# A change to a kernel

A Trainium2 kernel in raw Bass. Each change is traced through the code before it is run; then its result is given, and at the end why.

## The inputs

From the reference program:

~~~python
D_MODEL = 1024
BATCH = 1
SEQ = 128
DEPTH = 1
DEC_BATCH = 1
DEC_SEQ = 512
PAST_LEN = 128
GRID_W = 64
N_HEADS = 8
QK_DIM = 64
V_DIM = 2 * QK_DIM
QK_COLS = N_HEADS * 2 * QK_DIM
V_COLS = N_HEADS * V_DIM
AXIS_DIM = QK_DIM // 2
ROPE_BASE = 10000.0
CONV_W = D_MODEL
CONV_K = 3
N_GROUPS = 4
EXPERTS_PER_GROUP = 4
N_EXPERTS = N_GROUPS * EXPERTS_PER_GROUP
TOP_K = 2
D_EXPERT = 512
Q_BLOCK = 128
IN_COLS = 3 * CONV_W + 2 * QK_COLS + V_COLS + 2 * D_MODEL
EPS = 1e-6
kernel_name = "hybrid_diffusion_conv_diffattn_hmoe_step"
_drawn_inputs = setup_inputs
def setup_inputs(seed: int = 0) -> dict:
    key = jax.random.key(seed)
    ks = jax.random.split(key, 32)
    f32 = jnp.float32
    def nrm(k, shape, scale=1.0):
        return jax.random.normal(k, shape, f32) * scale
    d = D_MODEL
    return {
        "x_prompt": nrm(ks[0], (BATCH, SEQ, d)),
        "x_sample": nrm(ks[1], (DEC_BATCH, DEC_SEQ, d)),
        "cache_k": nrm(ks[2], (DEC_BATCH, DEPTH, PAST_LEN, N_HEADS, 2, QK_DIM)),
        "cache_v": nrm(ks[3], (DEC_BATCH, DEPTH, PAST_LEN, N_HEADS, V_DIM)),
        "c": nrm(ks[4], (DEC_BATCH, d)),
        "c_ctx": nrm(ks[5], (d,)),
        "w_ada": nrm(ks[6], (DEPTH, d, 6 * d), d ** -0.5),
        "b_ada": nrm(ks[7], (DEPTH, 6 * d), 0.02),
        "norm1_g": 1.0 + nrm(ks[8], (DEPTH, d), 0.02),
        "w_in": nrm(ks[9], (DEPTH, d, IN_COLS), d ** -0.5),
        "conv_w": nrm(ks[10], (DEPTH, CONV_K, CONV_W), CONV_K ** -0.5),
        "w_conv_out": nrm(ks[11], (DEPTH, CONV_W, d), CONV_W ** -0.5),
        "q_norm_g": 1.0 + nrm(ks[12], (DEPTH, QK_DIM), 0.02),
        "k_norm_g": 1.0 + nrm(ks[13], (DEPTH, QK_DIM), 0.02),
        "lambda_q1": nrm(ks[14], (DEPTH, QK_DIM), 0.1),
        "lambda_k1": nrm(ks[15], (DEPTH, QK_DIM), 0.1),
        "lambda_q2": nrm(ks[16], (DEPTH, QK_DIM), 0.1),
        "lambda_k2": nrm(ks[17], (DEPTH, QK_DIM), 0.1),
        "subln_g": 1.0 + nrm(ks[18], (DEPTH, V_DIM), 0.02),
        "w_attn_out": nrm(ks[19], (DEPTH, V_COLS, d), V_COLS ** -0.5),
        "w_o": nrm(ks[20], (DEPTH, d, d), d ** -0.5),
        "norm2_g": 1.0 + nrm(ks[21], (DEPTH, d), 0.02),
        "w_grp": nrm(ks[22], (DEPTH, d, N_GROUPS), d ** -0.5),
        "b_grp": nrm(ks[23], (DEPTH, N_GROUPS), 0.01),
        "w_exp": nrm(ks[24], (DEPTH, d, N_EXPERTS), d ** -0.5),
        "b_exp": nrm(ks[25], (DEPTH, N_EXPERTS), 0.01),
        "w1": nrm(ks[26], (DEPTH, N_EXPERTS, d, D_EXPERT), d ** -0.5),
        "w3": nrm(ks[27], (DEPTH, N_EXPERTS, d, D_EXPERT), d ** -0.5),
        "w2": nrm(ks[28], (DEPTH, N_EXPERTS, D_EXPERT, d), D_EXPERT ** -0.5),
    }
def setup_inputs(seed=0):
    import zlib
    import numpy as np
    out = dict(_drawn_inputs(seed))
    spreads = {}
    factors = {'q_norm_g': 6.288,
     'k_norm_g': 2.826,
     'lambda_q1': 8.0,
     'lambda_q2': 4.457,
     'lambda_k2': 3.253,
     'subln_g': 13.319,
     'b_grp': 15.51,
     'b_exp': 14.283,
     'cache_k': 8.0,
     'cache_v': 8.0,
     'norm2_g': 3.943}
    for name, (base, spread) in spreads.items():
        noise = np.random.default_rng([zlib.crc32(name.encode()), seed]).standard_normal(out[name].shape)
        drawn = base * np.exp(spread * noise) if base else spread * noise
        out[name] = __import__('jax').numpy.asarray(drawn.astype(out[name].dtype))
    for name, factor in factors.items():
        out[name] = (out[name] * factor).astype(out[name].dtype)
    return out
~~~

## The kernel

This version passes the check below. Parts that the changes do not touch are left out, as marked.

~~~python
import math
from contextlib import ExitStack
import numpy as np
import concourse.bass as bass
from concourse import mybir
P = 128
D = 1024
N_LAT = 512
N_CTX = 128
T = N_LAT + N_CTX
NT = T // P
CTX = NT - 1
KT = D // P
HEADS = 8
QK = 64
# ... lines 16 to 20 left out
EXPERTS = 16
EGROUPS = 4
FF = 512
SLOTS = 128
SLOT_BITS = 7
CHUNKS = T // SLOTS
CH = 4096
PAIR_ROWS = 1024
PAIRS_ALL = 2 * PAIR_ROWS
# ... lines 30 to 41 left out
ROWS = sum(n for _, n in ROW.values())
# ... lines 43 to 52 left out
def psum_jobs():
# ... lines 54 to 86 left out
    last = NT - 1
    jobs += [("rank", last - 1, "dve"), ("x2T", 2 * last + 1, "act"), ("logitT", last, "act"), ("route", last, "dve"), ("rank", last, "dve")]
    return jobs + [("count", 0, "dve")]
JOBS = psum_jobs()
INDEX = {(kind, n): j for j, (kind, n, _) in enumerate(JOBS)}
EMPTIED = []
_count = {"dve": 0, "act": 0}
for _, _, _who in JOBS:
    _count[_who] += 1
    EMPTIED.append((_who, _count[_who]))
# ... lines 97 to 102 stand in the diff
    if kind == "ada":
        return INDEX[name]
    if kind == "o":
        return INDEX[("wo", 2 * NT - 2 + n)]
    if kind in ("conv", "attn"):
        return INDEX[({"conv": "cv", "attn": "at"}[kind], 4 * n + 3)]
# ... lines 109 to 114 left out
def build(nc, io):
    f32, i32, u32 = mybir.dt.float32, mybir.dt.int32, mybir.dt.uint32
    ALU, ACT, AX = mybir.AluOpType, mybir.ActivationFunctionType, mybir.AxisListType.X
    mult, add, sub = ALU.mult, ALU.add, ALU.subtract
    with ExitStack() as ctx:
        def sb(name, cols, dt=f32, rows=P):
            return ctx.enter_context(nc.sbuf_tensor(name, [rows, cols], dt))
        def sem(name):
            return ctx.enter_context(nc.semaphore(name))
        ring = sb("weight_ring", W_SLOTS * CH)
        x_sb = sb("x", NT * D)
        cols = sb("cols", COLS)
        rows = sb("rows", ROWS)
        mod = sb("mod", 96)
        rwts = sb("router_weights", KT * 20)
        ident = sb("ident", P)
# ... lines 131 to 137 stand in the diff
        chunk_of = sb("chunk_of", 2 * NT, u32)
        ropeC = sb("ropeC", 2 * 4 * 64)
        ropeS = sb("ropeS", 2 * 4 * 64)
        eps = sb("eps", 1)
        neglam = sb("neglam", 8)
        qkstat = sb("qkstat", 2 * 16)
        sm = sb("softmax_stats", 4 * 8)
        ostat = sb("ostat", 2 * NT * HEADS)
# ... lines 146 to 156 stand in the diff
        pair_vals = sb("pair_values", 2 * NT)
        meta = sb("expert_counts", 48, i32)
        arena = sb("arena", 10240 + 17408)
        Z = 10240
        def at(off, n, rows_=P):
            return arena[0:rows_, off:off + n]
        hT = at(0, KT * T).rearrange("p (k t) -> p k t", k=KT)
        o_tok = at(5120, NT * D).rearrange("p (i n) -> p i n", i=NT)
        qT = at(Z, 2560).rearrange("p (h t) -> p h t", h=GROUP_HEADS)
        kT = at(Z + 2560, 3072).rearrange("p (h t) -> p h t", h=GROUP_HEADS)
        v_sb = at(Z + 5632, 3072).rearrange("p (i n) -> p i n", i=NT + 1)
# ... lines 168 to 173 stand in the diff
        kc = at(Z + 16896, 512)
        ropet = at(Z + 8704, 512)
        xn = at(5120, NT * D).rearrange("p (i n) -> p i n", i=NT)
        rowpackT = at(Z, P, 64)
        oT = at(Z, KT * T).rearrange("p (k t) -> p k t", k=KT)
        uT = at(Z + 5120, KT * T).rearrange("p (k t) -> p k t", k=KT)
        mixT = at(5120, KT * T).rearrange("p (k t) -> p k t", k=KT)
        PADW = T + 4
# ... lines 182 to 190 left out
        h2 = at(Z + 5120, NT * D).rearrange("p (i n) -> p i n", i=NT)
        x2T = at(Z, KT * T).rearrange("p (i k t) -> p i k t", i=NT, k=KT)
# ... lines 193 to 196 left out
        g_less, g_exp = at(Z + 15352, 4 * NT), at(Z + 15372, 4 * NT)
        e_less, e_exp = at(Z + 15392, NT), at(Z + 15397, NT)
        sums = at(Z + 15402, 2 * NT)
# ... lines 200 to 207 stand in the diff
        hh = at(Z + 512, 512)
        hhT = at(Z + 1024, 512).rearrange("p (k s) -> p k s", k=4)
        acc_lat = [at(Z + 1536 + 1024 * b, 1024) for b in range(2)]
        acc_ctx = [at(Z + 8192 + 1024 * b, 1024) for b in range(2)]
        gated = at(Z + 7168, 1024)
        gate2 = at(Z + 5120, 2048).rearrange("p (v n) -> p v n", v=2)
        slot = [ring[:, CH * s:CH * (s + 1)] for s in range(W_SLOTS)]
        gu_slot = [slot[2], slot[3], slot[0], slot[1]]
# ... lines 216 to 227 stand in the diff
            return w[:, 512 * n:512 * (n + 1)].rearrange("(k p) n -> p k n", p=P)
        def up_src(w, e):
            return w[e].rearrange("(k p) n -> p k n", p=P)
        def down_src(e):
            return io["w2"][e].rearrange("(k p) n -> p k n", p=P)
# ... lines 233 to 238 left out
        s_emptied = {"dve": sem("emptied_by_dve"), "act": sem("emptied_by_act")}
        s_pool, s_dve, s_act = sem("pool_steps"), sem("dve_steps"), sem("act_steps")
        s_const = sem("constants_made")
# ... lines 242 to 257 left out
        s_x2ss, s_x2sum, s_x2sd, s_h2, s_h2out = sem("x2_squares"), sem("x2_sums"), sem("x2_sqrt"), sem("h2_ready"), sem("h2_stored")
# ... lines 259 to 261 left out
        s_slot = sem("slot_tokens_ready")
        s_xg = [sem(f"tokens_gathered{b}") for b in range(XG)]
        s_T, s_xgT, s_gu, s_sg, s_hh, s_HT, s_hhT, s_d = (sem(n) for n in (
# ... lines 265 to 273 stand in the diff
        s_ofx, s_ofw, s_ofy, s_ofst = sem("more_tokens_gathered"), sem("more_weights_loaded"), sem("more_rows_put"), sem("more_rows_confirmed")
        s_outx = sem("x2_stored")
        block = ctx.enter_context(nc.Block())
        def emptied(eng, j):
            who, count = EMPTIED[j]
            eng.wait_ge(s_emptied[who], count)
        def job_done(eng, kind, n):
            eng.wait_ge(s_job, INDEX[(kind, n)] + 1)
        def job_psum(kind, n):
            return pair[INDEX[(kind, n)] % PAIRS]
        def more_chunks(eng, body):
            eng.wait_ge(s_meta, 1)
            total = eng.value_load(meta[0:1, 32:33], min_val=0, max_val=EXPERTS * CHUNKS)
            with eng.If(total > 0):
                with eng.Fori(0, EXPERTS) as e:
                    count = eng.value_load(meta[0:1, bass.ds(e, 1)], min_val=0, max_val=T)
                    base = eng.value_load(meta[0:1, bass.ds(e + 16, 1)], min_val=0, max_val=EXPERTS * CHUNKS)
                    with eng.Fori(1, CHUNKS) as c:
                        with eng.If(count > c * SLOTS):
                            body(e, c, base + c - 1)
        @block.sync
        def _(sp):
            sp.dma_start(cols[:, :], io["cols"]).then_inc(s_cols, 16)
            sp.dma_start(rows[:, :], io["rows"].to_broadcast([P, ROWS])).then_inc(s_rows, 16)
            def load_chunk(n):
                if n >= W_SLOTS:
                    sp.wait_ge(s_job, last_use(CHUNK_LIST[n - W_SLOTS]) + 1)
                sp.dma_start(slot[n % W_SLOTS].rearrange("p (k n) -> p k n", k=KT), chunk_src(CHUNK_LIST[n])).then_inc(s_w[n % W_SLOTS], 16)
            load_chunk(0)
            sp.dma_start(x_sb[:, 0:4 * D].rearrange("p (i n) -> p i n", i=4), io["x_sample"].rearrange("(i p) n -> p i n", p=P)).then_inc(s_x, 16)
            sp.dma_start(x_sb[:, 4 * D:], io["x_prompt"]).then_inc(s_x, 16)
            for n in range(1, 4):
                load_chunk(n)
            sp.dma_start(ropet, io["rope"]).then_inc(s_rope, 16)
            sp.dma_start(rwts[:, :], io["w_route"]).then_inc(s_rwts, 16)
            for n in range(4, 24):
                load_chunk(n)
            sp.wait_ge(s_rowsT, 1)
            sp.dma_start(rows_dram, rowpackT[:, :]).then_inc(s_rowsout, 16)
            sp.wait_ge(s_rowsout, 16)
            for n in range(24, 30):
                load_chunk(n)
            def mod_row(dst, r):
                return sp.dma_start(dst, rows_dram[8 * r:8 * (r + 1), :].rearrange("a b -> (a b)").unsqueeze(0).to_broadcast([P, D]))
            emptied(sp, INDEX[("cb", KT - 1)])
# ... lines 319 to 322 left out
            job_done(sp, "at", KT - 1)
            for s in range(2):
                for v in range(2):
                    mod_row(mod2[:, s, v, :], 2 * (s + 1) + v).then_inc(s_m2rows, 16)
            def load_gate_up(e, b):
                for j, w in enumerate((io["w1"], io["w3"])):
# ... lines 329 to 357 stand in the diff
                    sp.dma_start(gu_slot[j].rearrange("p (k n) -> p k n", k=KT), up_src(w, e)).then_inc(s_ofw, 16)
                sp.dma_start(down[0].rearrange("p (k n) -> p k n", k=4), down_src(e)).then_inc(s_ofw, 16)
            more_chunks(sp, more)
            job = sp.value_load(meta[0:1, 32:33], min_val=0, max_val=EXPERTS * CHUNKS)
            sp.wait_ge(s_outx, 16 * NT)
            sp.wait_ge(s_put, 32 * EXPERTS)
            with sp.If(job > 0):
                sp.wait_ge(s_ofst, job)
                sp.sem_inc(s_ofst, 1)
            sp.wait_ge(s_nk, 16 * GROUPS)
            sp.wait_ge(s_nv, 16 * GROUPS)
        @block.gpsimd
        def _(pool):
            steps = [0]
            def link(ins):
                steps[0] += 1
                ins.then_inc(s_pool, 1)
                pool.wait_ge(s_pool, steps[0])
            nc.gpsimd.memset(ones[:, :], 1.0).then_inc(s_const, 1)
            link(nc.gpsimd.memset(ident[:, :], 0.0))
            nc.gpsimd.affine_select(out=ident[:, :], in_=ident[:, :], compare_op=ALU.not_equal, fill=1.0, base=0,
                                    pattern=[[-1, P]], channel_multiplier=1).then_inc(s_const, 1)
# ... lines 380 to 387 stand in the diff
                which, i = divmod(zz, NT)
                b = z % 2
                if zz == 0:
# ... lines 391 to 393 left out
                    pool.dma_start(kc, io["cache_k"][:, GW * g:GW * (g + 1)]).then_inc(s_kc[g], 16)
                    pool.dma_start(v_sb[:, 4, :], io["cache_v"][:, GW * g:GW * (g + 1)]).then_inc(s_vc[g], 16)
                pool.wait_ge(s_zn, z + 1)
                if z >= 2:
                    job_done(pool, "qkT", z - 2)
                if z == 11:
                    pool.wait_ge(s_nk, 16)
                if i == CTX:
# ... lines 402 to 404 left out
                    if which == 1:
                        pool.wait_ge(s_zr, z + 1)
                        pool.dma_start(io["new_k"][:, GW * g:GW * (g + 1)], qk_r[b]).then_inc(s_nk, 16)
                    continue
                src = qk_n[b].rearrange("p (s x a f) -> p s x a f", s=8, x=2, a=2)
                dst = qk_r[b].rearrange("p (s x a f) -> p s x a f", s=8, x=2, a=2)
                sin = ropeS[:, 256 * which + 64 * i:256 * which + 64 * (i + 1)].rearrange("p (x a f) -> p x a f", x=2, a=2)
                nc.gpsimd.tensor_tensor(dst[:, :, :, 0, :], src[:, :, :, 1, :], sin[:, :, 0, :].unsqueeze(1).to_broadcast([P, 8, 2, 16]), mult)
                link(nc.gpsimd.tensor_tensor(dst[:, :, :, 1, :], src[:, :, :, 0, :], sin[:, :, 1, :].unsqueeze(1).to_broadcast([P, 8, 2, 16]), mult))
                pool.wait_ge(s_m1, z + 1 - (z // 5))
# ... lines 415 to 423 stand in the diff
                nc.gpsimd.indirect_dma_start(acc_ctx[b], None, io["y_prompt"], bass.IndirectOffsetOnAxis(ap=ctx_, axis=0),
                                             bounds_check=N_CTX - 1, oob_is_err=False).then_inc(signal, 16)
            def put_lat(b, lat, signal):
                nc.gpsimd.indirect_dma_start(io["y_sample"], bass.IndirectOffsetOnAxis(ap=lat, axis=0), acc_lat[b], None,
                                             bounds_check=N_LAT - 1, oob_is_err=False).then_inc(signal, 16)
            def put_ctx(b, ctx_, signal):
                nc.gpsimd.indirect_dma_start(io["y_prompt"], bass.IndirectOffsetOnAxis(ap=ctx_, axis=0), acc_ctx[b], None,
# ... lines 431 to 471 stand in the diff
                put_lat(0, idxc[:, 2:3], s_ofy)
                put_ctx(0, idxc[:, 3:4], s_ofy)
# ... lines 474 to 477 left out
        def _(act):
            A = nc.scalar.activation
            def evict(kind, n, out, in_, func=ACT.Copy):
                job_done(act, kind, n)
                return A(out, in_, func).then_inc(s_emptied["act"], 1)
            def ada_copy(n):
                if n >= 2:
                    job_done(act, "adaT", n - 2)
                evict("ada", n, ada_rows[n % 2][:, :], job_psum("ada", n)[0:2, 0:512])
# ... lines 487 to 489 left out
            for i in range(NT):
                A(xn[:, i, :], x_sb[:, D * i:D * (i + 1)], ACT.Square, accum_out=stat[:, i:i + 1]).then_inc(s_xss, 1)
            act.wait_ge(s_xss, NT)
            act.wait_ge(s_const, 4)
            A(stat[:, NT:2 * NT], stat[:, 0:NT], ACT.Sqrt, bias=eps[:, :], scale=1.0 / D).then_inc(s_xsd, 1)
            act.wait_ge(s_xrs, 1)
            for i in range(NT):
                A(xn[:, i, :], x_sb[:, D * i:D * (i + 1)], ACT.Copy, scale=stat[:, 2 * NT + i:2 * NT + i + 1]).then_inc(s_xn, 1)
# ... lines 498 to 500 left out
            for k in range(1, KT, 2):
# ... lines 502 to 505 left out
                last.then_inc(s_emptied["act"], 1)
            act.wait_ge(s_lamx, 1)
            A(neglam[:, 2:4], neglam[:, 0:2], ACT.Exp).then_inc(s_lame, 1)
            def qk_stats(z):
# ... lines 510 to 513 left out
                A(qk_s[b], job_psum("qk", z)[:, 0:512], ACT.Square).then_inc(s_sq, 1)
                act.wait_ge(s_ss, z + 1)
                A(qkstat[:, 16 * b + 8:16 * b + 16], qkstat[:, 16 * b:16 * b + 8], ACT.Sqrt, bias=eps[:, :], scale=1.0 / QK).then_inc(s_sd, 1)
            def qkT_copy(z):
# ... lines 518 to 520 left out
                if which == 0:
                    dst = qT[:, :, P * i:P * (i + 1)]
                else:
                    off = P * i if i < CTX else KEYS
                    dst = kT[:, :, off:off + P]
                evict("qkT", z, dst, src)
            for g in range(GROUPS):
# ... lines 528 to 544 left out
                act.dma_start(io["new_v"][:, GW * g:GW * (g + 1)], v_sb[:, 5, :]).then_inc(s_nv, 16)
                def probs_T(n):
# ... lines 547 to 551 left out
                    A(aT[n % 2][:, 0:w], psum[:, 3072:3072 + w], ACT.Copy).then_inc(s_aT, 1)
# ... lines 553 to 570 left out
            act.wait_ge(s_emptied["act"], EMPTIED[INDEX[("rowsT", 0)]][1])
# ... lines 572 to 580 left out
            for j in range(2 * NT):
                i, half = divmod(j, 2)
                job_done(act, "oT", j)
                A(oT[:, 4 * half:4 * half + 4, P * i:P * (i + 1)], job_psum("oT", j)[:, 0:512].rearrange("p (h t) -> p h t", h=4),
                  ACT.Copy, scale=rowpack[:, 0:1]).then_inc(s_emptied["act"], 1)
            for n in range(KT):
                if n >= 1:
                    emptied(act, INDEX[("cv", n - 1)])
                evict("gc", n, t_gc, job_psum("gc", n)[:, 0:T], ACT.Sigmoid)
                if n >= 1:
                    emptied(act, INDEX[("at", n - 1)])
                evict("ga", n, t_ga, job_psum("ga", n)[:, 0:T], ACT.Sigmoid)
            for j in range(2 * NT):
                i, half = divmod(j, 2)
                act.wait_ge(s_x2, j + 1)
                A(h2[:, i, 512 * half:512 * (half + 1)], x_sb[:, D * i + 512 * half:D * i + 512 * (half + 1)], ACT.Square,
                  accum_out=stat[:, j:j + 1]).then_inc(s_x2ss, 1)
                evict("x2T", j, x2T[:, i, 4 * half:4 * half + 4, :], job_psum("x2T", j)[:, 0:512].rearrange("p (k t) -> p k t", k=4))
                if half:
                    act.wait_ge(s_x2sum, i + 1)
                    A(stat[:, 3 * NT + i:3 * NT + i + 1], stat[:, 2 * NT + i:2 * NT + i + 1], ACT.Sqrt, bias=eps[:, :],
                      scale=1.0 / D).then_inc(s_x2sd, 1)
                    evict("logitT", i, logitT[i % 2], job_psum("logitT", i)[0:20, 0:P])
            act.wait_ge(s_h2, NT)
            act.dma_start(h2_dram[P * CTX:P * NT, :], h2[:, CTX, :]).then_inc(s_h2out, 16)
# ... lines 606 to 616 stand in the diff
            def gate(k):
                act.wait_ge(s_gu, k + 1)
                A(sg, psum[:, 1024:1536], ACT.Silu).then_inc(s_sg, 1)
            def hidden_T(k):
                act.wait_ge(s_HT, k + 1)
                A(hhT.rearrange("p k s -> p (k s)"), psum[:, 2048:2560], ACT.Copy).then_inc(s_hhT, 1)
            tokens_T(0)
            gate(0)
            tokens_T(1)
            hidden_T(0)
            with act.Fori(1, EXPERTS - 1) as e:
                gate(e)
                tokens_T(e + 1)
# ... lines 630 to 632 left out
            def more(e, c, k):
                tokens_T(k + EXPERTS)
# ... lines 635 to 638 left out
        def _(dve):
            V = nc.vector
            steps = [0]
            def link(ins):
                steps[0] += 1
                ins.then_inc(s_dve, 1)
                dve.wait_ge(s_dve, steps[0])
            V.memset(eps[:, :], EPS).then_inc(s_const, 1)
            dve.wait_ge(s_xsd, 1)
            V.reciprocal(stat[:, 2 * NT:3 * NT], stat[:, NT:2 * NT]).then_inc(s_xrs, 1)
            def ada_copy(n):
                job_done(dve, "adaT", n)
                V.tensor_tensor(mod[:, 8 * n:8 * n + 8].rearrange("p (n v) -> p n v", v=2),
                                job_psum("adaT", n)[:, 0:8].rearrange("p (n v) -> p n v", v=2),
                                col("b_ada")[:, 4 * n:4 * n + 4].unsqueeze(2).to_broadcast([P, 4, 2]), add).then_inc(s_emptied["dve"], 1)
# ... lines 654 to 659 left out
            for k in range(0, KT, 2):
# ... lines 661 to 664 left out
                last.then_inc(s_emptied["dve"], 1)
# ... lines 666 to 668 left out
            V.reduce_sum(neglam[:, 0:2], qk_s[0][:, 0:128].rearrange("p (a n) -> p a n", a=2), axis=AX).then_inc(s_lamx, 1)
# ... lines 670 to 686 left out
            def qk_norm(z):
# ... lines 688 to 692 left out
                V.reduce_sum(ss, qk_s[b].rearrange("p (s d) -> p s d", d=QK), axis=AX).then_inc(s_ss, 1)
# ... lines 694 to 699 left out
                ins.then_inc(s_emptied["dve"], 1)
# ... lines 701 to 707 left out
            for g in range(GROUPS):
# ... lines 709 to 728 left out
                for m in range(items + 3):
# ... lines 730 to 732 left out
                    if m < items:
# ... lines 734 to 739 left out
                        V.reduce_max(st[:, 0:2], S2, axis=AX, negate=True).then_inc(s_max, 1)
# ... lines 741 to 758 left out
            V.tensor_tensor(r_bias.rearrange("p (v n) -> p v n", v=2), job_psum("rbias", 0)[:, 0:40].rearrange("p (v n) -> p v n", v=2),
                            row("b_route").unsqueeze(1).to_broadcast([P, 2, 20]), add).then_inc(s_emptied["dve"], 1)
# ... lines 761 to 784 left out
            for n in range(KT):
# ... lines 786 to 790 left out
                V.tensor_tensor(t_m[b][:, N_LAT + 3:T + 3], ps[:, N_LAT:T], t_cc[b][:, N_LAT:T], mult).then_inc(s_emptied["dve"], 1)
# ... lines 792 to 798 left out
                V.tensor_tensor(uT[:, n, N_LAT:T], ps[:, N_LAT:T], t_cv[b][:, N_LAT + 2:T + 2], mult).then_inc(s_emptied["dve"], 1)
            for n in range(KT):
                emptied(dve, INDEX[("gc", n)])
                job_done(dve, "cv", n)
                V.tensor_tensor(mixT[:, n, :], job_psum("cv", n)[:, 0:T], t_gc, mult).then_inc(s_emptied["dve"], 1)
# ... lines 804 to 807 left out
                V.tensor_tensor(t_at, job_psum("at", n)[:, 0:T], t_ga, mult).then_inc(s_emptied["dve"], 1)
# ... lines 809 to 815 left out
            def residual(j):
# ... lines 817 to 820 left out
                V.tensor_tensor(t_wo, job_psum("wo", j)[:, 0:512], gate1[:, int(i == CTX), 512 * n:512 * (n + 1)],
                                mult).then_inc(s_emptied["dve"], 1)
# ... lines 823 to 837 left out
            def h2_shifted(i):
                V.tensor_tensor(h2[:, i, :], h2[:, i, :], mod2[:, 1, int(i == CTX), :], add).then_inc(s_h2, 1)
# ... lines 840 to 845 left out
            def tile_ranks(i):
                return rt[i][:, 64:66]
            def tile_places(i):
                return rt[i][:, 66:68]
            def choose(i):
# ... lines 851 to 856 left out
                V.scalar_tensor_tensor(out=logit, in0=job_psum("route", i)[:, 0:20], scalar=rstd(i), in1=r_bias[:, 20 * v:20 * (v + 1)],
                                       op0=mult, op1=add).then_inc(s_emptied["dve"], 1)
# ... lines 859 to 880 left out
                link(V.reduce_sum(tile_places(i), rt[i][:, 68:100].rearrange("p (j e) -> p j e", j=2), axis=AX))
                last = V.tensor_tensor(e_less[:, i:i + 1], m2, m1, sub)
                if i == CTX:
                    last.then_inc(s_rexp_in, 1)
            def places(i):
                job_done(dve, "rank", i)
                work = rt[i][:, 68:100].rearrange("p (j e) -> p j e", j=2)
                V.tensor_tensor(work, tile_masks(i), job_psum("rank", i)[:, 0:16].unsqueeze(1).to_broadcast([P, 2, 16]),
                                mult).then_inc(s_emptied["dve"], 1)
                emptied(dve, INDEX[("rank", i)])
                link(V.reduce_sum(tile_ranks(i), work, axis=AX))
                mine = chunk_of[:, 2 * i:2 * i + 2]
                link(V.tensor_copy(mine, tile_ranks(i)))
                link(V.tensor_scalar(mine, mine, SLOT_BITS, None, ALU.logical_shift_right))
                V.scalar_tensor_tensor(out=tile_places(i), in0=mine, scalar=1.0, in1=tile_places(i), op0=mult, op1=add)
                link(V.scalar_tensor_tensor(out=tile_ranks(i), in0=mine, scalar=-float(SLOTS), in1=tile_ranks(i), op0=mult, op1=add))
# ... lines 897 to 903 stand in the diff
            for j in range(1, 2 * NT):
                residual(j - 1)
# ... lines 906 to 919 left out
            places(NT - 1)
            dve.wait_ge(s_table, NT)
            V.tensor_scalar(idxp[:, :], table_psum, float(PAIRS_ALL), None, add).then_inc(s_pairs, 1)
            dve.wait_ge(s_pairs, 1)
            V.tensor_scalar(idx[:, :], idxp[:, :], PAIR_ROWS - 1, None, ALU.bitwise_and).then_inc(s_slot, 1)
            link(V.tensor_scalar(idx_lat[:, :], idxp[:, :], PAIRS_ALL + PAIR_ROWS - 1, None, ALU.bitwise_and))
            V.tensor_scalar(idx_ctx[:, :], idx_lat[:, :], N_LAT, None, ALU.bitwise_xor)
            dve.wait_ge(s_slot, 1)
            V.tensor_scalar(is_ctx[:, :], idx[:, :], float(N_LAT), None, ALU.is_ge).then_inc(s_rows_of, 1)
            dve.wait_ge(s_rexp, 1)
            gsum, whole = sums[:, 0:NT], sums[:, NT:2 * NT]
# ... lines 931 to 937 stand in the diff
            link(V.tensor_scalar(over, counts, float(SLOTS), None, ALU.is_gt))
            for c in range(2, CHUNKS):
                link(V.scalar_tensor_tensor(out=over, in0=counts, scalar=float(SLOTS * c), in1=over, op0=ALU.is_gt, op1=add))
            V.memset(scan, 0.0)
            link(V.memset(scan2, 0.0))
# ... lines 943 to 947 left out
            link(V.tensor_copy(meta[:, 0:16], counts))
            link(V.tensor_copy(meta[:, 16:32], a[:, 15:31]))
            V.tensor_copy(meta[:, 32:33], a[:, 31:32]).then_inc(s_meta, 1)
# ... lines 951 to 959 stand in the diff
                                       op1=add).then_inc(s_gate, 1)
            def add_rows(k, b, landed=None):
                dve.wait_ge(s_gate, k + 1)
                for half in range(2):
                    dve.wait_ge(s_d, k * 2 + (half + 1))
                    part = gated[:, 512 * half:512 * (half + 1)]
                    V.tensor_tensor(part, psum[:, 2560 + 512 * half:3072 + 512 * half], part, mult).then_inc(s_prod, 1)
                    dve.wait_ge(s_prod, k * 2 + (half + 1))
                    if landed is not None:
                        dve.wait_ge(s_acc, landed)
                    rows_ = acc_lat[b][:, 512 * half:512 * (half + 1)]
                    last = V.tensor_tensor(rows_, rows_, part, add)
# ... lines 972 to 986 stand in the diff
            more_chunks(dve, more)
        @block.tensor
        def _(pe):
            mm, tr = nc.tensor.matmul, nc.tensor.transpose
            def open_job(kind, n):
                j = INDEX[(kind, n)]
                if j >= PAIRS:
                    emptied(pe, j - PAIRS)
                return pair[j % PAIRS]
# ... lines 996 to 999 left out
            pe.wait_ge(s_const, 4)
            pe.wait_ge(s_siluc, 1)
            sc = silu_c[:, :].rearrange("p (k v) -> p k v", v=2)
            def ada(n):
                ps = open_job("ada", n)
                w = chunk(("ada", n))
                for k in range(KT):
                    last = mm(ps[0:2, 0:512], sc[:, k, :], w[:, k, :], start=(k == 0), stop=(k == KT - 1))
# ... lines 1008 to 1107 left out
            mm(ps[:, 0:40], ones[:, :], r_part, start=True, stop=True).then_inc(s_job, 1)
# ... lines 1109 to 1139 left out
            def x2_T(j):
# ... lines 1141 to 1143 left out
                for t in range(4):
                    lo = D * i + 512 * half + P * t
                    last = tr(ps[:, P * t:P * (t + 1)], x_sb[:, lo:lo + P], ident[:, :])
                last.then_inc(s_job, 1)
            def logit_T(i):
                ps = open_job("logitT", i)
                for half in range(2):
                    emptied(pe, INDEX[("x2T", 2 * i + half)])
                    for k in range(4 * half, 4 * half + 4):
                        last = mm(ps[0:20, 0:P], rw_fold[:, int(i == CTX), k, :], x2T[:, i, k, :], start=(k == 0), stop=(k == KT - 1))
# ... lines 1154 to 1158 left out
            def rank(i):
                ps = open_job("rank", i)
                pe.wait_ge(s_mask, i + 1)
                last = mm(ps[:, 0:16], tri[:, :], rt[i][:, 32:48], start=True, stop=(i == 0))
                if i:
                    last = mm(ps[:, 0:16], ones[:, :], rt[i - 1][:, 48:64], start=False, stop=True)
                last.then_inc(s_job, 1)
# ... lines 1166 to 1172 stand in the diff
                emptied(pe, INDEX[("at", n)])
            for j in range(2 * NT):
                ps = open_job("wo", j)
# ... lines 1176 to 1194 left out
            mm(ps[:, 0:16], ones[:, :], rt[NT - 1][:, 48:64], start=True, stop=True).then_inc(s_job, 1)
            emptied(pe, INDEX[("count", 0)])
            def tokens_T(k, gathered, value, b):
                pe.wait_ge(gathered, value)
                for t in range(KT):
                    last = tr(psum[:, P * t:P * (t + 1)], xg[b][:, P * t:P * (t + 1)], ident[:, :])
                last.then_inc(s_T, 1)
            def gate_up(k, loaded, value, b):
                pe.wait_ge(s_xgT, k + 1)
                pe.wait_ge(loaded, value)
                for j in range(2):
                    w = gu_slot[2 * b + j].rearrange("p (k n) -> p k n", k=KT)
                    for t in range(KT):
                        last = mm(psum[:, 1024 + 512 * j:1536 + 512 * j], xgT[:, t, :], w[:, t, :], start=(t == 0), stop=(t == KT - 1))
                last.then_inc(s_gu, 1)
            def hidden_T(k):
                pe.wait_ge(s_hh, k + 1)
                for t in range(4):
                    last = tr(psum[:, 2048 + P * t:2048 + P * (t + 1)], hh[:, P * t:P * (t + 1)], ident[:, :])
                last.then_inc(s_HT, 1)
            def down_proj(k, loaded, value, b, first=False):
# ... lines 1216 to 1220 left out
                w = down[b].rearrange("p (k n) -> p k n", k=4)
                for half in range(2):
                    for t in range(4):
# ... lines 1224 to 1229 stand in the diff
            hidden_T(0)
            gate_up(1, s_wgu[1], 32, 1)
            tokens_T(2, s_xg[2], 16, 2)
            down_proj(0, s_wd[0], 16, 0, first=True)
            hidden_T(1)
            gate_up(2, s_wgu[0], 64, 0)
            tokens_T(3, s_xg[3], 16, 3)
            down_proj(1, s_wd[1], 16, 1)
            hidden_T(2)
            with pe.Fori(0, 3) as it:
                for j in range(4):
                    e, b = 4 * it + 3 + j, (1 + j) % 2
                    gate_up(e, s_wgu[b], it * 64 + 32 * ((3 + j) // 2 + 1), b)
                    tokens_T(e + 1, s_xg[j], it * 16 + 32, j)
                    down_proj(e - 1, s_wd[1 - b], it * 32 + 16 * ((2 + j) // 2 + 1), 1 - b)
                    hidden_T(e)
            gate_up(15, s_wgu[1], 32 * 8, 1)
            down_proj(14, s_wd[0], 16 * 8, 0)
# ... lines 1248 to 1254 stand in the diff
            more_chunks(pe, more)
def rope_tables():
    grid_w, axis = 64, QK // 2
    tok = np.arange(N_LAT)
    pos = np.stack([tok // grid_w, tok % grid_w], axis=1).astype(np.float32)
    inv = (1.0 / (np.float32(10000.0) ** (np.arange(0, axis, 2, dtype=np.float32) / np.float32(axis)))).astype(np.float32)
# ... lines 1261 to 1264 left out
def kernel(**inputs):
# ... lines 1266 to 1269 left out
    def by_partition(a):
        return a.reshape(-1, P).T
    cT = np.stack([by_partition(x["c"][0]), by_partition(x["c_ctx"])], axis=2).reshape(P, 16)
# ... lines 1273 to 1276 left out
    rows = np.concatenate([x["q_norm_g"][0], x["k_norm_g"][0], x["lambda_q1"][0], x["lambda_k1"][0], x["lambda_q2"][0], x["lambda_k2"][0],
# ... lines 1278 to 1285 left out
    f32, u32 = mybir.dt.float32, mybir.dt.uint32
    io = {name: nc.dram_tensor("in_" + name, a.shape, f32, kind="ExternalInput").ap() for name, a in arrays.items()}
    outs = {"y_prompt": (N_CTX, D), "y_sample": (N_LAT, D), "new_k": (P, D), "new_v": (P, D)}
    for name, shape in outs.items():
        io[name] = nc.dram_tensor(name, shape, f32, kind="ExternalOutput").ap()
    for name, shape, dt in (("rows_scratch", (64, P), f32), ("h2_scratch", (T, D), f32), ("y_scratch", (PAIRS_ALL, D), f32),
                            ("table_scratch", (SLOTS, EXPERTS * CHUNKS), u32)):
        io[name] = nc.dram_tensor(name, shape, dt, kind="Internal").ap()
# ... lines 1294 to 1297 left out
~~~

## The check

Each version is built for the chip and then run in the instruction-level simulator with its race detector on. The run must end, and the outputs must be finite and agree with the reference within bounds. A version can fail by a data race, a semaphore race, a deadlock, NaN or inf, wrong values, a read of memory that it has not written, or a refusal by the build. The simulator fills memory that was never written with NaN and refuses most reads of bytes that still belong to an earlier tile. The race detector takes semaphore waits and drains, with what follows from them, as order. Queue order serves between TensorE's matmuls and transposes, except in the row-tile case below; on another engine it does not order a compute instruction's write after an earlier compute instruction's read, whatever the distance. It also counts as data races, when nothing orders them, two engines on one PSUM bank and 32-partition quadrant, reads included; two matmuls from different row tiles of one tiling mode into one bank and quadrant; and two Pool instructions in which different Q7 cores both read or both write the same 16 partitions, the cores being counted from each operand's start partition. A wait on an engine's compute instruction covers its earlier compute instructions. Most reads of SBUF or PSUM bytes last written under another tensor's name are refused, padding included.

## Change 1, to the kernel above

~~~diff
--- before.py
+++ after.py
@@ -97,6 +97,7 @@
 CHUNK_LIST = weight_chunks()
 CHUNK = {name: n for n, name in enumerate(CHUNK_LIST)}
 PAIRS = 4
+ORDER = list(range(EXPERTS))
 XG = 4
 def last_use(name):
     kind, n = name
@@ -131,7 +132,6 @@
         ones = sb("ones", P)
         tri = sb("tri", P)
         silu_c = sb("silu_c", 16)
-        ada_rows = [sb(f"ada_rows{b}", 512, rows=2) for b in range(2)]
         a1 = sb("scale1_g", 16)
         rowpack = sb("rowpack", 64)
         stat = sb("stat", 5 * NT)
@@ -146,11 +146,12 @@
         ramp = sb("ramp", P, u32)
         idx = sb("slot_tokens", EXPERTS * CHUNKS, u32)
         idxp = sb("slot_pairs", EXPERTS * CHUNKS, u32)
-        idx_lat = ramp[:, 0:EXPERTS * CHUNKS]
+        idx_lat = sb("slot_rows_lat", EXPERTS * CHUNKS, u32)
+        ramp80 = ramp[:, 0:EXPERTS * CHUNKS]
         idx_ctx = sb("slot_rows_ctx", EXPERTS * CHUNKS, u32)
         is_ctx = ropeC[:, 0:EXPERTS * CHUNKS]
-        w_slot = ropeC[:, 128:128 + EXPERTS + 1]
-        ctx_now = ropeC[:, 160:161]
+        w_slot = ropeC[:, 80:80 + EXPERTS * CHUNKS]
+        ctx_now, w_now = ropeC[:, 160:161], ropeC[:, 161:162]
         idxc = sb("slot_now", 4, u32)
         unused = sb("unused", 3)
         comb = sb("pair_weights", 2 * NT)
@@ -168,6 +169,7 @@
         prob = [at(Z + 8704 + 1280 * b, 1280).rearrange("p (c k) -> p c k", c=2) for b in range(2)]
         amix = [at(Z + 11264 + 640 * b, 640) for b in range(2)]
         aT = [at(Z + 12544 + 640 * b, 640) for b in range(2)]
+        ada_rows = [at(Z + 9984 + 512 * b, 512, 2) for b in range(2)]
         qk_n = [at(Z + 13824 + 512 * b, 512) for b in range(2)]
         qk_s = [at(Z + 14848 + 512 * b, 512) for b in range(2)]
         qk_r = [at(Z + 15872 + 512 * b, 512) for b in range(2)]
@@ -200,8 +202,8 @@
         logitT = [at(Z + 15424 + P * b, P, 20) for b in range(2)]
         counts, over, scan, scan2 = at(Z + 15680, 16), at(Z + 15696, 16), at(Z + 15712, 32), at(Z + 15744, 32)
         down = [at(5120, CH), at(Z + 10240, CH)]
-        slot_hot = [at(4096 + 512 * b, 2 * SLOTS).rearrange("p (j s) -> p j s", j=2) for b in range(2)]
-        pair_hot = [at(4352 + 512 * b, 2 * EXPERTS * CHUNKS).rearrange("p (j e) -> p j e", j=2) for b in range(2)]
+        slot_hot = [t.rearrange("p (j s) -> p j s", j=2) for t in [at(4096 + 256 * i, 2 * SLOTS) for i in range(NT - 1)] + [ropeS[:, 0:2 * SLOTS]]]
+        pair_hot = [at(Z + 15776 + 160 * b, 2 * EXPERTS * CHUNKS).rearrange("p (j e) -> p j e", j=2) for b in range(2)]
         xg = [at(1024 * b, 1024) for b in range(XG)]
         xgT = at(4096, 1024).rearrange("p (k s) -> p k s", k=KT)
         sg = at(Z, 512)
@@ -216,12 +218,12 @@
         psum = ctx.enter_context(nc.psum_tensor("psum", [P, 4096], f32))
         pair = [psum[:, 1024 * j:1024 * (j + 1)] for j in range(PAIRS)]
         table_psum = pair[PAIRS - 1][:, 512:512 + EXPERTS * CHUNKS]
+        weight_psum = pair[PAIRS - 2][:, 512:512 + EXPERTS * CHUNKS]
         def col(name):
             return cols[:, COL[name][0]:COL[name][0] + COL[name][1]]
         def row(name):
             return rows[:, ROW[name][0]:ROW[name][0] + ROW[name][1]]
         rows_dram, h2_dram = io["rows_scratch"], io["h2_scratch"]
-        w_dram = nc.dram_tensor("w_scratch", (PAIRS_ALL, 1), f32, kind="Internal").ap()
         def chunk_src(name):
             kind, n = name
             w = {"ada": io["w_ada"], "in": io["w_in"], "conv": io["w_conv_out"], "attn": io["w_attn_out"], "o": io["w_o"]}[kind]
@@ -265,9 +267,8 @@
             "xg_transposed", "xgT_copied", "gate_up_done", "silu_done", "hidden_ready", "hidden_transposed", "hiddenT_copied", "down_done"))
         s_gate, s_prod = sem("slot_gates_ready"), sem("y_gated")
         s_ylat, s_y = sem("lat_rows_added"), sem("ctx_rows_added")
-        s_wfill = sem("pair_weights_filled")
-        s_comb, s_wout, s_rows_of = sem("pair_weights_ready"), sem("pair_weights_stored"), sem("slot_rows_ready")
-        s_ws = [sem(f"slot_weights_gathered{b}") for b in range(XG)]
+        s_whot, s_wtable, s_wslot = sem("weight_rows_ready"), sem("weights_summed"), sem("slot_weights_ready")
+        s_rows_of = sem("slot_rows_ready")
         s_acc, s_put = sem("rows_gathered"), sem("rows_put_back")
         s_wgu = [sem(f"gate_up_loaded{b}") for b in range(2)]
         s_wd = [sem(f"down_loaded{b}") for b in range(2)]
@@ -329,29 +330,29 @@
                     sp.dma_start(gu_slot[2 * b + j].rearrange("p (k n) -> p k n", k=KT), up_src(w, e)).then_inc(s_wgu[b], 16)
             def load_down(e, b):
                 sp.dma_start(down[b].rearrange("p (k n) -> p k n", k=4), down_src(e)).then_inc(s_wd[b], 16)
-            load_gate_up(0, 0)
-            for i in range(NT):
+            load_gate_up(ORDER[0], 0)
+            for i in range(NT - 1):
                 sp.wait_ge(s_x2, 2 * i + 2)
-                dst = io["y_prompt"] if i == CTX else io["y_sample"][P * i:P * (i + 1), :]
-                sp.dma_start(dst, x_sb[:, D * i:D * (i + 1)]).then_inc(s_outx, 16)
-                if i < CTX:
-                    sp.wait_ge(s_h2, i + 1)
-                    sp.dma_start(h2_dram[P * i:P * (i + 1), :], h2[:, i, :]).then_inc(s_h2out, 16)
+                sp.dma_start(io["y_sample"][P * i:P * (i + 1), :], x_sb[:, D * i:D * (i + 1)]).then_inc(s_outx, 16)
+                sp.wait_ge(s_h2, i + 1)
+                sp.dma_start(h2_dram[P * i:P * (i + 1), :], h2[:, i, :]).then_inc(s_h2out, 16)
             job_done(sp, "wo", 2 * NT - 1)
-            load_gate_up(1, 1)
+            load_gate_up(ORDER[1], 1)
             sp.wait_ge(s_xg[0], 16)
-            load_down(0, 0)
+            sp.dma_start(io["y_prompt"], x_sb[:, D * CTX:D * NT]).then_inc(s_outx, 16)
+            load_down(ORDER[0], 0)
             emptied(sp, INDEX[("wo", 2 * NT - 1)])
-            load_down(1, 1)
+            load_down(ORDER[1], 1)
             sp.wait_ge(s_h2out, 16 * NT)
             for v in range(2):
                 mod_row(gate2[:, v, :], 6 + v).then_inc(s_g2rows, 16)
-            with sp.Fori(0, (EXPERTS - 2) // 2) as it:
-                for b in range(2):
-                    sp.wait_ge(s_gu, 2 * it + b + 1)
-                    load_gate_up(2 * it + b + 2, b)
-                    sp.wait_ge(s_d, 4 * it + 2 * b + 2)
-                    load_down(2 * it + b + 2, b)
+            for k in range(1, EXPERTS):
+                if k + 1 < EXPERTS:
+                    sp.wait_ge(s_gu, k)
+                    load_gate_up(ORDER[k + 1], (k + 1) % 2)
+                if 2 <= k:
+                    sp.wait_ge(s_d, 2 * k - 2)
+                    load_down(ORDER[k], k % 2)
             def more(e, c, k):
                 sp.wait_ge(s_d, k * 2 + 2 * EXPERTS)
                 for j, w in enumerate((io["w1"], io["w3"])):
@@ -380,8 +381,6 @@
             link(nc.gpsimd.memset(tri[:, :], 0.0))
             nc.gpsimd.affine_select(out=tri[:, :], in_=tri[:, :], compare_op=ALU.is_ge, fill=1.0, base=0,
                                     pattern=[[-1, P]], channel_multiplier=1).then_inc(s_const, 1)
-            pool.wait_ge(s_const, 1)
-            pool.dma_start(w_dram.rearrange("(p n) o -> p (n o)", p=P), ones[:, 0:PAIRS_ALL // P]).then_inc(s_wfill, 16)
             nc.gpsimd.iota(ramp[:, :], pattern=[[1, P]], base=0, channel_multiplier=0).then_inc(s_ramp, 1)
             for z in range(2 * NT * GROUPS):
                 g, zz = divmod(z, 2 * NT)
@@ -415,9 +414,6 @@
                 nc.gpsimd.tensor_tensor(qk_r[b], qk_r[b], qk_s[b], add).then_inc(s_zr, 1)
             def gather(b, index, signal):
                 nc.gpsimd.indirect_dma_start(xg[b], None, h2_dram, bass.IndirectOffsetOnAxis(ap=index, axis=0)).then_inc(signal, 16)
-            def gather_weight(column, index, signal):
-                nc.gpsimd.indirect_dma_start(w_slot[:, column:column + 1], None, w_dram, bass.IndirectOffsetOnAxis(ap=index, axis=0),
-                                             bounds_check=PAIRS_ALL - 1, oob_is_err=False).then_inc(signal, 16)
             def take_rows(b, lat, ctx_, signal):
                 nc.gpsimd.indirect_dma_start(acc_lat[b], None, io["y_sample"], bass.IndirectOffsetOnAxis(ap=lat, axis=0),
                                              bounds_check=N_LAT - 1, oob_is_err=False).then_inc(signal, 16)
@@ -431,41 +427,37 @@
                                              bounds_check=N_CTX - 1, oob_is_err=False).then_inc(signal, 16)
             pool.wait_ge(s_slot, 1)
             pool.wait_ge(s_h2out, 16 * NT)
-            for e in range(XG):
-                gather(e, idx[:, e * CHUNKS:e * CHUNKS + 1], s_xg[e])
-            pool.wait_ge(s_wout, 32)
-            for e in range(XG):
-                gather_weight(e, idxp[:, e * CHUNKS:e * CHUNKS + 1], s_ws[e])
+            def column(k):
+                return slice(ORDER[k] * CHUNKS, ORDER[k] * CHUNKS + 1)
+            for k in range(XG):
+                gather(k, idx[:, column(k)], s_xg[k])
             pool.wait_ge(s_rows_of, 1)
             pool.wait_ge(s_outx, 16 * NT)
-            for e in range(EXPERTS):
-                lat, ctx_ = idx_lat[:, e * CHUNKS:e * CHUNKS + 1], idx_ctx[:, e * CHUNKS:e * CHUNKS + 1]
-                if e:
-                    pool.wait_ge(s_put, 32 * e)
-                take_rows(e % 2, lat, ctx_, s_acc)
-                if e + XG < EXPERTS:
-                    pool.wait_ge(s_T, e + 1)
-                    gather(e % XG, idx[:, (e + XG) * CHUNKS:(e + XG) * CHUNKS + 1], s_xg[e % XG])
-                pool.wait_ge(s_ylat, e + 1)
-                put_lat(e % 2, lat, s_put)
-                pool.wait_ge(s_y, e + 1)
-                put_ctx(e % 2, ctx_, s_put)
-                if e + XG < EXPERTS:
-                    gather_weight(e + XG, idxp[:, (e + XG) * CHUNKS:(e + XG) * CHUNKS + 1], s_ws[e % XG])
+            for k in range(EXPERTS):
+                lat, ctx_ = idx_lat[:, column(k)], idx_ctx[:, column(k)]
+                if k:
+                    pool.wait_ge(s_put, 32 * k)
+                take_rows(k % 2, lat, ctx_, s_acc)
+                if k + XG < EXPERTS:
+                    pool.wait_ge(s_T, k + 1)
+                    gather(k % XG, idx[:, column(k + XG)], s_xg[k % XG])
+                pool.wait_ge(s_ylat, k + 1)
+                put_lat(k % 2, lat, s_put)
+                pool.wait_ge(s_y, k + 1)
+                put_ctx(k % 2, ctx_, s_put)
             copies = steps[0]
             def more(e, c, k):
                 pool.wait_ge(s_T, k + EXPERTS)
                 pool.wait_ge(s_put, 32 * EXPERTS)
                 now = bass.ds(e * CHUNKS + c, 1)
                 nc.gpsimd.tensor_copy(idxc[:, 0:1], idx[:, now])
-                nc.gpsimd.tensor_copy(idxc[:, 1:2], idxp[:, now])
+                nc.gpsimd.tensor_copy(w_now, w_slot[:, now])
                 nc.gpsimd.tensor_copy(idxc[:, 2:3], idx_lat[:, now])
                 nc.gpsimd.tensor_copy(idxc[:, 3:4], idx_ctx[:, now])
                 nc.gpsimd.tensor_copy(ctx_now[:, 0:1], is_ctx[:, now]).then_inc(s_pool, 1)
                 pool.wait_ge(s_pool, k + (copies + 1))
                 nc.gpsimd.tensor_tensor(unused[:, 0:1], ones[:, 0:1], ones[:, 0:1], mult)
                 gather(0, idxc[:, 0:1], s_ofx)
-                gather_weight(EXPERTS, idxc[:, 1:2], s_ofx)
                 take_rows(0, idxc[:, 2:3], idxc[:, 3:4], s_ofx)
                 pool.wait_ge(s_y, k + EXPERTS + 1)
                 nc.gpsimd.tensor_tensor(unused[:, 1:2], ones[:, 0:1], ones[:, 0:1], mult)
@@ -606,11 +598,6 @@
             act.wait_ge(s_rexp_in, 1)
             A(g_exp, g_less, ACT.Exp)
             A(e_exp, e_less, ACT.Exp).then_inc(s_rexp, 1)
-            act.wait_ge(s_comb, 1)
-            act.wait_ge(s_wfill, 16)
-            for j in range(2):
-                act.dma_start(w_dram[PAIR_ROWS * j:PAIR_ROWS * j + T, :].rearrange("(i p) o -> p (i o)", p=P),
-                              comb[:, NT * j:NT * (j + 1)], allow_slow_non_contiguous=True).then_inc(s_wout, 16)
             def tokens_T(k):
                 act.wait_ge(s_T, k + 1)
                 A(xgT.rearrange("p k s -> p (k s)"), psum[:, 0:1024], ACT.Copy).then_inc(s_xgT, 1)
@@ -897,7 +884,7 @@
                 if i >= 2:
                     dve.wait_ge(s_table, i - 1)
                 for j in range(2):
-                    V.tensor_scalar(slot_hot[i % 2][:, j, :], ramp[:, 0:SLOTS], tile_ranks(i)[:, j:j + 1], None, ALU.is_equal)
+                    V.tensor_scalar(slot_hot[i][:, j, :], ramp[:, 0:SLOTS], tile_ranks(i)[:, j:j + 1], None, ALU.is_equal)
                     last = V.tensor_scalar(pair_hot[i % 2][:, j, :], ramp[:, 0:EXPERTS * CHUNKS], tile_places(i)[:, j:j + 1],
                                            pair_vals[:, NT * j + i:NT * j + i + 1], ALU.is_equal, mult)
                 last.then_inc(s_hot, 1)
@@ -931,7 +918,16 @@
             link(V.reduce_sum(gsum, g_exp.rearrange("p (i n) -> p i n", i=NT), axis=AX))
             link(V.scalar_tensor_tensor(out=whole, in0=e_exp, scalar=1.0, in1=gsum, op0=add, op1=mult))
             link(V.reciprocal(comb[:, 0:NT], whole))
-            V.tensor_tensor(comb[:, NT:2 * NT], comb[:, 0:NT], e_exp, mult).then_inc(s_comb, 1)
+            link(V.tensor_tensor(comb[:, NT:2 * NT], comb[:, 0:NT], e_exp, mult))
+            for i in range(NT):
+                if i >= 2:
+                    dve.wait_ge(s_wtable, i - 1)
+                for j in range(2):
+                    last = V.tensor_scalar(pair_hot[i % 2][:, j, :], ramp80, tile_places(i)[:, j:j + 1],
+                                           comb[:, NT * j + i:NT * j + i + 1], ALU.is_equal, mult)
+                last.then_inc(s_whot, 1)
+            dve.wait_ge(s_wtable, NT)
+            V.tensor_copy(w_slot, weight_psum).then_inc(s_wslot, 1)
             job_done(dve, "count", 0)
             V.tensor_copy(counts, job_psum("count", 0)[:, 0:16]).then_inc(s_emptied["dve"], 1)
             emptied(dve, INDEX[("count", 0)])
@@ -951,9 +947,10 @@
             dve.wait_ge(s_g2rows, 32)
             link(V.tensor_tensor(gate2[:, 1, :], gate2[:, 1, :], gate2[:, 0, :], sub))
             dve.wait_ge(s_rows_of, 1)
-            def hidden(k, column):
+            dve.wait_ge(s_wslot, 1)
+            def hidden(k, weight):
                 dve.wait_ge(s_sg, k + 1)
-                V.scalar_tensor_tensor(out=hh, in0=psum[:, 1536:2048], scalar=w_slot[:, column:column + 1], in1=sg,
+                V.scalar_tensor_tensor(out=hh, in0=psum[:, 1536:2048], scalar=weight, in1=sg,
                                        op0=mult, op1=mult).then_inc(s_hh, 1)
             def slot_gates(flag):
                 V.scalar_tensor_tensor(out=gated, in0=gate2[:, 1, :], scalar=flag, in1=gate2[:, 0, :], op0=mult,
@@ -972,15 +969,15 @@
                 last.then_inc(s_ylat, 1)
                 V.tensor_tensor(acc_ctx[b], acc_ctx[b], gated, add).then_inc(s_y, 1)
             for e in range(EXPERTS):
-                dve.wait_ge(s_ws[e % XG], 16 * (e // XG + 1))
-                hidden(e, e)
+                chosen = slice(ORDER[e] * CHUNKS, ORDER[e] * CHUNKS + 1)
+                hidden(e, w_slot[:, chosen])
                 if e:
                     add_rows(e - 1, (e - 1) % 2, 32 * e)
                     dve.wait_ge(s_y, e)
-                slot_gates(is_ctx[:, e * CHUNKS:e * CHUNKS + 1])
+                slot_gates(is_ctx[:, chosen])
             add_rows(EXPERTS - 1, (EXPERTS - 1) % 2, 32 * EXPERTS)
             def more(e, c, k):
-                hidden(k + EXPERTS, EXPERTS)
+                hidden(k + EXPERTS, w_now)
                 dve.wait_ge(s_y, k + EXPERTS)
                 slot_gates(ctx_now[:, 0:1])
                 add_rows(k + EXPERTS, 0)
@@ -1166,7 +1163,7 @@
             def table(i):
                 pe.wait_ge(s_hot, i + 1)
                 for j in range(2):
-                    last = mm(table_psum, slot_hot[i % 2][:, j, :], pair_hot[i % 2][:, j, :], start=(i == 0 and j == 0),
+                    last = mm(table_psum, slot_hot[i][:, j, :], pair_hot[i % 2][:, j, :], start=(i == 0 and j == 0),
                               stop=(i == NT - 1 and j == 1))
                 last.then_inc(s_table, 1)
             for n in range(KT):
@@ -1224,6 +1221,12 @@
                         last = mm(psum[:, 2560 + 512 * half:3072 + 512 * half], hhT[:, t, :], w[:, t, 512 * half:512 * (half + 1)],
                                   start=(t == 0), stop=(t == 3))
                     last.then_inc(s_d, 1)
+            for i in range(NT):
+                pe.wait_ge(s_whot, i + 1)
+                for j in range(2):
+                    last = mm(weight_psum, slot_hot[i][:, j, :], pair_hot[i % 2][:, j, :], start=(i == 0 and j == 0),
+                              stop=(i == NT - 1 and j == 1))
+                last.then_inc(s_wtable, 1)
             tokens_T(0, s_xg[0], 16, 0)
             gate_up(0, s_wgu[0], 32, 0)
             tokens_T(1, s_xg[1], 16, 1)
@@ -1248,7 +1251,7 @@
             hidden_T(15)
             down_proj(15, s_wd[1], 16 * 8, 1)
             def more(e, c, k):
-                tokens_T(k + EXPERTS, s_ofx, (k + 1) * 64, 0)
+                tokens_T(k + EXPERTS, s_ofx, (k + 1) * 48, 0)
                 gate_up(k + EXPERTS, s_ofw, (k + 1) * 48, 0)
                 hidden_T(k + EXPERTS)
                 down_proj(k + EXPERTS, None, 0, 0)
~~~

### Trace

1. Hunks in order.
- `ORDER` is the identity over 16 experts.
- `ada_rows` moves from its own tensors to arena Z+9984..Z+11008, two partitions.
- `idx_lat` becomes its own tensor of 80 u32. `ramp80` is a view of `ramp`. `w_slot` is ropeC 80..160 and `w_now` is ropeC 161.
- `slot_hot` becomes five buffers, four at arena 4096..5120 and one in ropeS 0..256. `pair_hot` moves to Z+15776..Z+16096.
- `weight_psum` is pair[2] columns 512..592. `w_dram` goes.
- Semaphores `s_wfill, s_comb, s_wout, s_ws` go. `s_whot, s_wtable, s_wslot` come.
- Sync: the y_prompt store moves behind `s_xg[0]`, and the weight loads become an unrolled loop.
- Pool: the fill and weight gathers go. `more` copies `w_slot[:, now]` into `w_now`.
- Scalar: the stores of `comb` go.
- Vector: five new pair_hot builds, the copy of `weight_psum`, and `hidden` takes a weight AP.
- Tensor: a new loop of ten matmuls before `tokens_T(0...)`, and `s_ofx` is counted in 48s.

2. `ada_rows`: `prob[1]` is Z+9984..Z+11264, so both buffers lie inside it. `ropet` ends at Z+9216 and `xn` ends at 10240 = Z, so neither touches them. Can an ada job run while attention writes `prob[1]`? The job list and the prob writers are in left-out lines, so this stays undecided.

3. ropeC: is_ctx 0..80, w_slot 80..160, ctx_now 160, w_now 161. These are disjoint, within 512 columns. SBUF shrinks by 4096 bytes and grows by 320.

4. `slot_hot`: buffer 3 ends at 4096+1024 = 5120, where `down[0]` begins. `xg` ends at 4096. `xgT` covers 4096..5120, and ScalarE writes it after `act.wait_ge(s_T, k + 1)`. The transposes that raise `s_T` follow the new matmuls on TensorE, whose matmuls complete in program order, so the last read of `slot_hot` is over by then. The fifth buffer, in ropeS, was last read by Pool's rope multiplications, which attention consumes through `s_zr` long before routing.

5. `pair_hot`: scan2 ends at Z+15776, exactly where pair_hot[0] begins, and pair_hot[1] ends at Z+16096, under the arena's end at Z+17408. The owners in lines 193 to 196 and 182 to 190 are left out. Within the routing loop, the rewrite at i = 2 waits for `s_table` >= 1. In the second build, i = 0 rewrites pair_hot[0], last read by table(4). `dve.wait_ge(s_table, NT)` stands before it, so that is ordered.

6. `weight_psum`: columns 2048+512 = 2560..2640, bank 5. `table_psum` starts at 3584, bank 7, so the two accumulations do not clear each other's bits. The first matmul has start at i = 0, j = 0 only and the rest accumulate, which is proper for one group. `down_proj` half 0 writes bank 5 as well. VectorE reads `weight_psum` before `s_wslot`, and `hidden(0)` follows that on VectorE, so down_proj(0) comes later through `s_hh`.

7. Sync loads: k = 1 waits `s_gu` >= 1, then loads expert 2 into buffer 0. k = 2 waits `s_gu` >= 2 for expert 3, then `s_d` >= 2 for down 2. k = 15 loads only down 15 after `s_d` >= 28. Totals: eight gate/up loads per buffer give 256 = 32 * 8, and down gives 16 * 8 = 128 each. These match the TensorE waits.

8. y_prompt store: `s_xg[0]` >= 16 follows `s_h2out` >= 16 * NT, which follows the last h2 and x2. Pool's gathers are issued before its `s_outx` wait, so no cycle forms here. In `more`, one gather and two takes give 48, matching `(k + 1) * 48`.

9. The new exchange between VectorE and TensorE. VectorE, after the comb ops:
- i = 0: writes pair_hot[0], `s_whot` = 1.
- i = 1: writes pair_hot[1], `s_whot` = 2.
- i = 2: `dve.wait_ge(s_wtable, i - 1)` needs `s_wtable` >= 1.
- After all five: `dve.wait_ge(s_wtable, NT)`, the copy to w_slot, then `job_done(dve, "count", 0)` and `V.tensor_copy(counts, ...).then_inc(s_emptied["dve"], 1)`.

10. TensorE in program order: the count matmul with `.then_inc(s_job, 1)`, then `emptied(pe, INDEX[("count", 0)])`. Only later, after the helper definitions (which emit nothing), comes the new loop: `pe.wait_ge(s_whot, i + 1)`, two matmuls, `s_wtable` += 1.

11. Is the `emptied` wait satisfiable before the new loop? `psum_jobs` returns `jobs + [("count", 0, "dve")]`, so count is the last job and `EMPTIED` gives it the total number of dve jobs. Each dve job adds one at its eviction. The last of these increments is the counts copy, which stands after the VectorE loop. With that copy outstanding, `s_emptied["dve"]` is one short.

12. Run it. TensorE raises `s_job` for count and blocks at `emptied(pe, count)`. VectorE signals `s_whot` 1 and 2, then at i = 2 blocks on `s_wtable` >= 1, still 0. TensorE would raise `s_wtable` only past its own wait, and VectorE would raise `s_emptied["dve"]` only past its loop. Does another engine raise either? In the printed lines `s_wtable` is raised only by the TensorE loop, and dve evictions are VectorE's. The cycle closes.

13. Could the old order have hidden this? Before the change, VectorE went from comb straight to the counts copy with no wait on TensorE work behind the count wait. The new waits create the cycle on every schedule.

14. Remaining places. `hidden` takes fp32 [P,1] scalars, which are legal. Its `in0` is PSUM and `in1` is SBUF, so one PSUM tensor input only. `w_now` is copied by Pool from SBUF, also legal. With the fill and weight DMAs gone, no printed line still waits on a removed semaphore.

15. Weighing. The certain fault is the cycle between `emptied(pe, INDEX[("count", 0)])` and `dve.wait_ge(s_wtable, 1)`. The `ada_rows` overlap with `prob[1]` would come earlier in time if an ada job overlapped attention, but no printed line shows that. The forecast is a hang: TensorE waits for the counts eviction and VectorE for the first weight matmuls.

Verdict before the run: it deadlocks (chance of passing: 3 in 100).

### Result

The version deadlocked.

~~~text
DeadlockException: Deadlock detected!
simulate(): machine quiescent with 22 timeline(s) still parked — deadlock:
  core 0 I-1578: parked on SemWait { wait: SyncWait { sync_type: semaphore, id: 181, ant_name: Some("xg_transposed"), wait_mode: sem_ge_imm, wait_value: Some(1), wait_reg: None }, receive_overhead_ns: 8 }
  core 0 I-163: parked on SemWait { wait: SyncWait { sync_type: semaphore, id: 183, ant_name: Some("gate_up_done"), wait_mode: sem_ge_imm, wait_value: Some(1), wait_reg: None }, receive_overhead_ns: 0 }
  core 0 I-3041: parked on SemWait { wait: SyncWait { sync_type: semaphore, id: 194, ant_name: Some("weights_summed"), wait_mode: sem_ge_imm, wait_value: Some(1), wait_reg: None }, receive_overhead_ns: 7 }
[cut]
~~~

## Trying a fix

Steps 11 and 12 found this cycle: `weights_summed` parked at 1 is VectorE's wait at i = 2, while TensorE sits at `emptied(pe, INDEX[("count", 0)])`. The `xg_transposed` and `gate_up_done` waits at 1 are downstream. The counts eviction must precede the weight exchange; moving it keeps TensorE's guard in place.

~~~diff
--- before.py
+++ after.py
@@ -920,4 +920,7 @@
             link(V.reciprocal(comb[:, 0:NT], whole))
             link(V.tensor_tensor(comb[:, NT:2 * NT], comb[:, 0:NT], e_exp, mult))
+            job_done(dve, "count", 0)
+            V.tensor_copy(counts, job_psum("count", 0)[:, 0:16]).then_inc(s_emptied["dve"], 1)
+            emptied(dve, INDEX[("count", 0)])
             for i in range(NT):
                 if i >= 2:
@@ -929,7 +932,4 @@
             dve.wait_ge(s_wtable, NT)
             V.tensor_copy(w_slot, weight_psum).then_inc(s_wslot, 1)
-            job_done(dve, "count", 0)
-            V.tensor_copy(counts, job_psum("count", 0)[:, 0:16]).then_inc(s_emptied["dve"], 1)
-            emptied(dve, INDEX[("count", 0)])
             link(V.tensor_scalar(over, counts, float(SLOTS), None, ALU.is_gt))
             for c in range(2, CHUNKS):
~~~

The count matmul needs nothing from the weight exchange, so VectorE can evict it first, and TensorE then reaches the ten weight matmuls. `counts` at Z+15680..Z+15696 misses both `pair_hot` buffers, and the number of evictions is unchanged. The remaining risk is a fault that the hang hid in the expert part: the unrolled loads, the new `w_slot`, or an arena owner in left-out lines. The printed counts agree, so passing is likely. Chance of passing: 85 in 100.

The patched version passed the check.

The run confirms that, with the counts eviction ahead of the weight exchange, the run ends and the values agree; the patched version was not run on a chip. The patch cures the cycle and keeps every part of the change. It gives up the freedom to build the weight rows before the count matmul is evicted. `emptied(dve, INDEX[("count", 0)])` moved too, though only the copy and the `job_done` wait before it had to. By the printed waits, placing TensorE's `emptied` wait below the ten matmuls would also break the cycle, so the counts eviction did not have to precede the exchange; no run tested that.

## Why change 1 failed

The rule is that an instruction stream reaches its later signals only after its earlier waits are met, so two streams must not each wait for a signal that stands behind the other's wait. It comes from the code's semaphore waits.

Before the change the wait on the count eviction was harmless: VectorE had no wait on later TensorE work between `comb` and the counts copy.

The waits hold equally on a chip, where the Trainium skill's page on debugging hangs lists unsatisfiable semaphore waits as a cause of hangs (not run).

The trace in hindsight. The forecast was right. Steps 10 to 12 decided it, and they hold: the `emptied` wait before the new TensorE loop, the counts copy after the VectorE loop, and the block at i = 2. Step 2, on `ada_rows` over `prob[1]`, and step 5, on the owners near `pair_hot`, rested on left-out lines. The patched version keeps both placements and passed, so the simulator's check found no fault in them; the failing run alone settles neither.

To carry over. When a change adds a two-way handshake between two engines, list the waits each already makes before its side of it, and check that the increment meeting each one does not stand, on the other engine, behind a wait for this engine's side.
